# A change to a kernel

A Trainium2 kernel in Tile. Each change is traced through the code before it is run; then its result is given, and at the end why.

## The inputs

From the reference program:

~~~python
D_MODEL = 1024
BATCH = 1
SEQ = 256
DEPTH = 2
GRID_W = 64
CTX_LEN = 256
N_EVEN = (DEPTH + 1) // 2
N_ODD = DEPTH // 2
D_FF = 4 * D_MODEL
N_MOD = 6
EPS = 1e-6
F32 = jnp.float32
MLA_HEADS = 8
MLA_NOPE = 64
MLA_ROPE = 32
MLA_V = 64
MLA_QK = MLA_NOPE + MLA_ROPE
MLA_Q_RANK = 3 * D_MODEL // 8
MLA_KV_RANK = D_MODEL // 4
ROPE_THETA = 10000.0
Q_BLOCK = 128
GLA_HEADS = 4
GLA_DK = 64
GLA_DV = 128
GLA_GATE_RANK = 16
GLA_GATE_NORM = 16.0
GLA_CHUNK = 64
GDN_HEADS = 8
GDN_DK = 64
GDN_DV = 128
GDN_CONV = 3
GDN_CHUNK = 64
EVEN_SPLITS = (MLA_Q_RANK, MLA_KV_RANK, MLA_ROPE,
               GLA_HEADS * GLA_DK, GLA_HEADS * GLA_DK, GLA_HEADS * GLA_DV, GLA_HEADS * GLA_DV,
               2 * GLA_GATE_RANK)
EVEN_IN = 2240
MIX_WIDTH = MLA_HEADS * MLA_V + GLA_HEADS * GLA_DV
GDN_QKV = 2 * GDN_HEADS * GDN_DK + GDN_HEADS * GDN_DV
ODD_SPLITS = (GDN_QKV, GDN_HEADS * GDN_DV, 2 * GDN_HEADS, 2 * GDN_HEADS)
ODD_IN = 3104
GDN_WIDTH = GDN_HEADS * GDN_DV
HEAD_DIM = 64
def setup_inputs(seed=0):
    out = dict(first_inputs(seed))
    for name, value in second_inputs(seed + 1).items():
        if name != "x":
            out[name + "_2"] = value
    return out
def setup_inputs(seed=0):
    import zlib
    import numpy as np
    out = dict(_drawn_inputs(seed))
    spreads = {}
    factors = {'mla_q_norm': 8.0,
     'mla_kv_norm': 6.1,
     'gla_gate_bias': 5.291,
     'gla_o_norm': 4.798,
     'gdn_o_norm': 3.016,
     'mem_norm_2': 4.318,
     'b_gate_r_2': 42.192,
     'b_gate_i_2': 8.0,
     'sinks_2': 11.147,
     'norm_kv_2': 8.0}
    for name, (base, spread) in spreads.items():
        noise = np.random.default_rng([zlib.crc32(name.encode()), seed]).standard_normal(out[name].shape)
        drawn = base * np.exp(spread * noise) if base else spread * noise
        out[name] = jnp.asarray(drawn.astype(out[name].dtype))
    for name, factor in factors.items():
        out[name] = (out[name] * factor).astype(out[name].dtype)
    return out
~~~

## The kernel

This version passes the check below. Parts that the changes do not touch are left out, as marked.

~~~python
import numpy as np
import concourse.bass as bass
import concourse.tile as tile
from concourse import mybir
F32 = mybir.dt.float32
F32R = mybir.dt.float32r
I32 = mybir.dt.int32
BF16 = mybir.dt.bfloat16
AF = mybir.ActivationFunctionType
ALU = mybir.AluOpType
AX = mybir.AxisListType
PSUM = bass.MemoryType.PSUM
# ... lines 13 to 92 left out
def make_consts():
# ... lines 94 to 96 left out
    inv = np.float32(10000.0) ** (-np.arange(0, 16, 2, dtype=np.float32) / np.float32(16))
# ... lines 98 to 106 left out
    same = (j // 64) == (i // 64)
# ... lines 108 to 156 left out
def host_arrays(i):
# ... lines 158 to 203 left out
    ar["gr"] = np.ascontiguousarray(cat([i["w_gate_r_2"][0], i["w_gate_i_2"][0]], 0).transpose(1, 0, 2).reshape(128, 1536))
# ... lines 205 to 212 left out
class Kern:
    def __init__(self, tc, aps, dump=None, stop=None):
        self.tc, self.nc, self.aps = tc, tc.nc, aps
        self.dump_cb, self.stop = dump, stop
        self.hold = []
        nc = tc.nc
        self.V, self.A, self.G, self.T, self.S = nc.vector, nc.scalar, nc.gpsimd, nc.tensor, nc.sync
    def dump(self, name, tiles):
        if self.dump_cb is not None:
            for i, t in enumerate(tiles):
                self.dump_cb(f"{name}_{i}", t)
# ... lines 224 to 233 left out
    def mm_ps(self):
        return self.pmm.tile([128, 512], F32, tag="mm", name="mm")
# ... lines 236 to 241 left out
    def units(self, n, name, dt=F32):
        return [self.unit(f"{name}{i}", dt) for i in range(n)]
# ... lines 244 to 247 left out
    def ftiles(self, n, name, R, dt=F32):
        if R == 512:
            return self.units(n, name, dt)
        us = self.units((n + 1) // 2, name, dt)
# ... lines 252 to 262 left out
        st = self.pwst.tile([128, 1024], F32, tag="wst", name="wst")[:, :cols]
        self.S.dma_start(st, ap)
        hi = self.pws.tile([128, 1024], F32R, tag="whi", name="whi")[:, :cols]
# ... lines 266 to 272 left out
        T = self.T
# ... lines 274 to 280 left out
        T = self.T
# ... lines 282 to 286 left out
    def side_by_side(self, ws, ks, ah, al, R):
        ks = range(ks) if isinstance(ks, int) else ks
        out = [self.mm_ps()[:, :R] for _ in ws]
        self.k_tiles(ws, ks, ah, al, out, True, True)
        return out
    def k_tiles(self, ws, ks, ah, al, out, first, last, paired=False):
        for n, k in enumerate(ks):
            for i, ((hi, lo), ps) in enumerate(zip(ws, out)):
# ... lines 295 to 299 left out
    def proj_tm(self, ap, ah, al, ntt, emit):
        ps = [self.mm_ps() for _ in range((ntt + 1) // 2)]
# ... lines 302 to 310 left out
        V = self.V
# ... lines 312 to 320 left out
    def rstd_cols(self, accs, n, R=256):
        nb = R // 128
        cp = self.sm_ps()
        for tb in range(nb):
            for i, a in enumerate(accs):
# ... lines 326 to 329 left out
    def bcast_rows(self, y):
        nb = y.shape[-1]
        bc = self.sm_ps()
        for tb in range(nb):
            self.T.matmul(bc[:, tb * 128:(tb + 1) * 128], lhsT=y[:, tb:tb + 1].to_broadcast([128, 128]),
                          rhs=self.ident, start=True, stop=True)
        return bc[:, :nb * 128]
# ... lines 337 to 343 left out
    def sq_accs(self, accs, src, f, eng, s=slice(0, 256)):
        if len(accs) == f // 7:
            accs.append(self.unit("acc"))
# ... lines 347 to 350 left out
    def body(self, es):
        tc, nc = self.tc, self.nc
        V, A, G, S = self.V, self.A, self.G, self.S
# ... lines 354 to 357 left out
        self.pu = pool("units", 43)
# ... lines 359 to 373 left out
        with tc.tile_pool(name="ada", bufs=2) as self.pada:
# ... lines 375 to 378 left out
            self.fillers = [self.ada_steps(0, range(16, 48 - 8), (0, 1), crow, [self.V])]
# ... lines 380 to 384 left out
            self.fillers = [self.ada_steps(0, range(48 - 8, 48), (0, 1), crow, [self.V]), self.ada_steps(1, range(16), (0, 1), crow, [self.V]), self.ada_steps(1, range(16, 48), (0,), crow, [self.V])]
            norm = self.mlp(0, None, None, 512, norm, (1, 1))
        self.dump("hL0", [h[:, f] for h in self.hs for f in range(8)])
# ... lines 388 to 393 left out
        self.fillers, self.sides = [self.memory_prep()], [self.memory_kv(l) for l in range(2)]
        acc = self.residual_out("dout", mix, 1, 2, 256, fills=2)
        self.drain(1)
# ... lines 397 to 400 left out
        self.dump("x1", [self.h[:, f] for f in range(8)])
# ... lines 402 to 404 left out
    def prep_c(self):
        A, S, aps = self.A, self.S, self.aps
        A.dma_start(self.vecs, aps["vecs"])
        row, one = self.units(4, "crow"), self.unit("one")
# ... lines 409 to 413 left out
        for n in range(4):
            ps, t = self.mm_ps(), self.tmp()
# ... lines 416 to 419 left out
    def ada_first(self, crow):
        V, A, T, S = self.V, self.A, self.T, self.S
        o = VEC_OFF["c"][0]
        cv = self.vecs[:, o:o + 16]
        t, col = self.small(32, "nwp")[:, :16], self.pc.tile([128, 8, 2], F32, name="cst")
        A.activation(t, cv, AF.Tanh, scale=0.5)
        V.scalar_tensor_tensor(t, t, 1.0, cv, ALU.add, ALU.mult)
        V.tensor_scalar(col, t.rearrange("p (b k) -> p k b", b=2), 0.5, None, ALU.mult)
        ps, pt = [self.mm_ps(), self.mm_ps()], "t" in 'kkkkhc.kkk.k.ttA.wttttttrrrrwT....' and self.mm_ps()
        rings = [{"s": self.pst, "w": self.pwst}[x] for x in 'sssswwww']
        rest = self.ada_steps(0, (12, 13, 14, 15), (0, 1), crow, [self.V, self.G], [{"s": self.pst, "w": self.pwst}[x] for x in 'ssssssss'])
        k = n = 0
        self.ready = []
        for c in 'kkkkhc.kkk.k.ttA.wttttttrrrrwT....':
            if c == "k":
                w = rings[k].tile([128, 1024], F32, tag="wst", name="adas")
                S.dma_start(w, self.aps["adas"][k])
                for i in range(2):
                    T.matmul(ps[i][0:2], lhsT=col[:, k], rhs=w[:, 512 * i:512 * i + 512], start=k == 0, stop=k == 7)
                k += 1
            elif c == "h":
                S.dma_start(self.h.rearrange("p t r -> p (t r)"), self.aps["xT"])
            elif c == "c":
                S.dma_start(self.hc.rearrange("p t r -> p (t r)"), self.aps["cT"])
            elif c == "r":
                next(rest)
            elif c == "w":
                self.ready.append(self.load_w(self.aps["ew"][len(self.ready)]))
            elif c == "t":
                w = self.unit("adat")
                S.dma_start(w, self.aps["adat"][n])
                T.matmul(pt[0:2], lhsT=col[:, n], rhs=w, start=n == 0, stop=n == 7)
# ... lines 452 to 455 left out
            elif c == "T":
                self.ada_cols([pt], self.mods[0][:, 4:8].unsqueeze(1), self.vec("adab0")[:, 4:8].unsqueeze(1))
            else:
                yield
    def ada_cols(self, ps, out, bias):
        n, cp = len(ps), self.sm_ps()
        for i, p in enumerate(ps):
# ... lines 463 to 469 left out
    def ada_steps(self, l, tiles, conds, crow, engs, rings=None):
        V, A, G = self.V, self.A, self.G
        for i, n in enumerate(tiles):
            w = (rings.pop(0) if rings else self.pwst).tile([128, 1024], F32, tag="wst", name="adaw")
# ... lines 474 to 484 left out
    def side(self, n):
        for _ in range(n):
            while self.sides:
                try:
                    next(self.sides[0])
# ... lines 490 to 492 left out
    def fill(self, n):
        for _ in range(n):
            while self.fillers:
                try:
                    next(self.fillers[0])
                    break
                except StopIteration:
                    self.fillers.pop(0)
    def by_turns(self, gens, turns):
        left = set(range(len(gens)))
        while left:
            for i in turns:
                if i in left:
                    try:
                        next(gens[i])
                        yield
                    except StopIteration:
                        left.discard(i)
    def drain(self, n):
        keep = len(self.fillers) - n
        while len(self.fillers) > max(keep, 0):
            self.fill(1)
    def mod(self, l, j):
        return self.mods[l][:, 8 * j:8 * j + 8, :]
    def memory_prep(self):
        memT = self.units(4, "memT")
# ... lines 519 to 523 left out
        self.mkT, self.mv = ([u.rearrange("p (t i) -> p t i", t=2) for u in self.units(2, n)] for n in ("mkT", "mv"))
# ... lines 525 to 533 left out
    def memory_kv(self, l):
        ah, al = self.mem
        mk, mv = self.aps[f"mk{l}"], self.aps[f"mv{l}"]
        for t in range(2):
            ps = self.mm_ps()[:, :256]
# ... lines 539 to 541 left out
        ps = self.mm_ps()
# ... lines 543 to 555 left out
    def norm_mod(self, n, l, accs, R, crow=None, sides=(0, 0, 0)):
        V, A = self.V, self.A
        if crow is not None:
            steps = self.ada_first(crow)
            next(steps)
            accs = self.sq_start()
            next(steps)
# ... lines 563 to 565 left out
        if crow is not None:
            next(steps)
        bc = self.bcast_rows(y)
# ... lines 569 to 572 left out
        def gains(fs):
            w = self.vec(f"n{n}_{l}")[:, fs].unsqueeze(2).to_broadcast([128, fs.stop - fs.start, nb])
# ... lines 575 to 578 left out
        for f in range(8):
            if crow is not None and (f == 0 or f > 3):
                next(steps)
                gains(slice(f, f + (1 if f else 4)))
            t = self.tmp(R)
            for b in range(nb):
                s = slice(256 * b, 256 * b + 256)
                V.tensor_tensor(t[:, s], self.hs[b][:, f], bc[:, s], ALU.mult)
                A.activation(t[:, s], t[:, s], AF.Identity, scale=g[:, f, b:b + 1], bias=sh[:, f, b:b + 1])
            self.split(t, ah[f], al[f])
        self.dump(f"ah{l}{n}", [t.bitcast(F32) for t in ah])
        self.dump(f"al{l}{n}", [t.bitcast(F32) for t in al])
        return ah, al
    def norm_halves(self, n, l, accs):
        V, A = self.V, self.A
        g = self.pc.tile([128, 8, 2], F32, name=f"gain{l}{n}")
        sh, sc = self.mod(l, 0 if n == 1 else 3), self.mod(l, 1 if n == 1 else 4)
        V.scalar_tensor_tensor(g, sc, 1.0, self.vec(f"n{n}_{l}").unsqueeze(2).to_broadcast([128, 8, 2]), ALU.add, ALU.mult)
        self.na = ah, al = self.units(8, "ah", F32R), self.units(8, "al", F32R)
        for b in (1, 0):
# ... lines 599 to 601 left out
            bc = self.bcast_rows(y)
            for f in range(8):
                t = self.tmp(256)
                V.tensor_tensor(t, self.hs[b][:, f], bc, ALU.mult)
# ... lines 606 to 608 left out
    def last_tiles(self, ws, kt, ah, al, emit, norm):
        ps = [self.mm_ps() for _ in ws]
        for b in (1, 0):
            s = slice(256 * b, 256 * b + 256)
            for i, w in enumerate(ws):
                self.gemm_fm(w, kt, [a[:, s] for a in ah], [a[:, s] for a in al], ps[i][:, s])
                emit(i + 8 - len(ws), b, ps[i])
                if b == 0 and i in (0, 1):
                    next(norm)
    def first_tiles(self, ws, norm):
        ah, al = self.na
        ps = [self.mm_ps() for _ in ws]
        for b in (1, 0):
# ... lines 622 to 629 left out
            for i, w in enumerate(ws):
                self.gemm_fm(w, 8, *a, ps[i][:, s])
                if i in (0, 1):
                    next(norm)
# ... lines 634 to 641 left out
    def residual_out(self, wname, mix, l, gate, R, cols=slice(0, 1024), norm=None, fills=0):
# ... lines 643 to 646 left out
        for f in range(4 if norm else 8):
            ps = self.mm_ps()[:, :R]
            self.gemm_fm(weights(f), k, *mix, ps)
            self.fill(fills)
# ... lines 651 to 654 left out
        self.dump(f"h_{wname}", [h[:, f] for h in self.hs for f in range(8)])
        return norm or accs
    def mlp(self, l, ah, al, R, norm=None, after=None, side_at=None):
        V, A, G = self.V, self.A, self.G
# ... lines 659 to 661 left out
        for q in range(4):
# ... lines 663 to 669 left out
            for f in range(8):
                if f < len(lead):
                    ps = lead[f]
                else:
                    ps = self.mm_ps()[:, :R]
                    self.gemm_fm(self.load_w(w1[8 * q + f]), 8, ah, al, ps)
                self.fill(int(f >= 1 * len(lead)) + int(R == 512 and q > 1) * (f % 4 == 0))
# ... lines 677 to 683 left out
            for f in range(4 if q == 3 and after else 8):
# ... lines 685 to 688 left out
                else:
                    ps = self.mm_ps()[:, :R]
                    self.gemm_fm(self.load_w(w2[8 * q + f]), 8, hh, hl, ps)
                if q < 3:
                    self.fill(1)
                self.add_residual(ps, f, gt, bs, accs, G if f < 6 else V)
        if after:
            self.drain(3)
# ... lines 697 to 700 left out
    def even_mixer(self, ah, al):
        V, A, G, T, S = self.V, self.A, self.G, self.T, self.S
# ... lines 703 to 706 left out
        ckh, ckl = self.units(2, "ckh", F32R), self.units(2, "ckl", F32R)
        cqh, cql = self.units(3, "cqh", F32R), self.units(3, "cql", F32R)
        kg = self.unit("kg")
        gq, gk, gv, gs = self.units(2, "gq"), self.units(2, "gk"), self.units(4, "gv"), self.units(4, "gs")
        lead = self.side_by_side(self.ready, 8, ah, al, 512)
        for t in range(14):
            if t == 10:
                for c in range(2):
                    self.proj_tm(self.aps["ewv"][2 * c:2 * c + 2], ah, al, 4,
                                 lambda tt, ps: A.copy(gv[tt][:, c * 256:c * 256 + 256], ps))
                    self.fill(3)
            if t < len(lead):
                ps = lead[t]
            else:
                ps = self.mm_ps()
                self.gemm_fm(self.load_w(ew[t]), 8, ah, al, ps)
                self.fill(1 + t % 2)
# ... lines 724 to 726 left out
            elif t < 5:
                self.split_scaled(ps, self.vec("qn")[:, t - 2:t - 1], cqh[t - 2], cql[t - 2])
# ... lines 729 to 741 left out
        ada, self.fillers = self.fillers[0], [gla]
# ... lines 743 to 745 left out
        for _ in gla:
# ... lines 747 to 749 left out
        for _ in ada:
            pass
        for _ in out:
# ... lines 753 to 760 left out
    def mla(self, ada, ck, cq, kg, acc_kv, acc_q, mh, ml):
        V, A, G, T, S = self.V, self.A, self.G, self.T, self.S
# ... lines 763 to 768 left out
        kr = self.unit("kr")
# ... lines 770 to 779 left out
        def project(g):
            qc, kc = self.units(4, "qc"), self.units(4, "kc")
# ... lines 782 to 837 left out
        def transposes(h):
            p = work.pop(h)
            pts = [None] * 3
            for n in (2, 0, 1):
                pt = self.sm_ps()
                for b in range(4):
                    kt, qt = 2 * n + b // 2, b % 2
                    src = p[qt][:, kt * 128:kt * 128 + 128] if n < 2 else p[2][:, qt * 256 + (kt - 4) * 128:qt * 256 + (kt - 4) * 128 + 128]
                    T.transpose(pt[:, b * 128:b * 128 + 128], src, self.ident)
                pts[n] = self.xunit("pT")
                A.copy(pts[n], pt) if n < 2 else V.tensor_copy(pts[n], pt)
# ... lines 849 to 859 left out
        for i in range(10):
# ... lines 861 to 870 left out
            if i % 2 == 0 and i > 0:
                po = outputs(i - 2)
                mh.append(self.unit("mh", F32R))
                ml.append(self.unit("ml", F32R))
                self.split(po, mh[-1], ml[-1])
            for _ in range(int('1111112111'[i])):
                next(ada, None)
            self.fill(int('0001211101'[i]))
    def gla(self, kg, gup, gq, gk, gv, gs, mh, ml):
        V, A, G, T, S = self.V, self.A, self.G, self.T, self.S
# ... lines 881 to 888 left out
        for d in range(2):
            for j in range(2):
                ps = self.mm_ps()
# ... lines 892 to 905 left out
        def states(j):
            qd, ki, st = qds[j], kis[j], sts[j]
            for d in range(2):
# ... lines 909 to 918 left out
                qdt = self.units(2, "qd")
# ... lines 920 to 932 left out
                pt = self.sm_ps()
                for blk in range(4):
                    T.transpose(pt[:, blk * 128:blk * 128 + 128], ke[:, blk * 128:blk * 128 + 128], self.ident)
                keT = self.units(2, "keT")
                for n in range(2):
                    G.memset(keT[n][64 - n * 64:128 - n * 64], 0.0)
                    A.copy(keT[n][n * 64:n * 64 + 64], pt[n * 64:n * 64 + 64])
                Sst = self.units(2, "Sst")
# ... lines 941 to 955 left out
                qd.append(qdt)
                ki.append(kit)
                st.append({c: Ss[n - 1] for n, c in enumerate(order) if n > 0})
                yield
        def outputs(j):
            qd, ki, st = qds[j], kis[j], sts[j]
            aa = []
            for hh in range(2):
                ad = []
                for d in range(2):
                    pa = self.mm_ps()
# ... lines 967 to 972 left out
                    ad.append(a)
                G.tensor_tensor(ad[0], ad[0], ad[1], ALU.add)
                aa.append(ad[0])
            yield
            x = self.small(32, "nwx")[:, :8]
            on = self.units(2, "on")
            for half in range(2):
                po = self.mm_ps()
# ... lines 981 to 1000 left out
            for hh in range(2):
                pt = self.sm_ps()
                for blk in range(4):
                    T.transpose(pt[:, blk * 128:blk * 128 + 128], on[blk // 2][:, ((blk % 2) * 2 + hh) * 128:((blk % 2) * 2 + hh) * 128 + 128], self.ident)
                t = self.tmp()
                V.scalar_tensor_tensor(t, pt, half_on, gs[2 * j + hh], ALU.mult, ALU.mult)
                mh.append(self.unit("mh", F32R))
                ml.append(self.unit("ml", F32R))
                self.split(t, mh[-1], ml[-1])
            yield
        parts = {"0": states(0), "1": states(1), "a": outputs(0), "b": outputs(1)}
        for c in '0000a111a1babb':
            next(parts[c])
            yield
    def odd_mixer(self, norm):
        V, A, G, T, S = self.V, self.A, self.G, self.T, self.S
        dw, pc = self.aps["dw"], self.pc
        def proj(t, R, lo_eng=None):
            if t < len(lead):
                return lead[t]
            ps = self.mm_ps()[:, :R]
# ... lines 1022 to 1044 left out
        def l2_bc(y, p, nb):
            bc, yb = self.sm_ps(), self.tmp(nb * 128)
            A.copy(yb.rearrange("p (n i) -> p n i", i=64), y[:, 2 * p * nb:2 * (p + 1) * nb].unsqueeze(2).to_broadcast([128, 2 * nb, 64]))
            for blk in range(nb):
                s = slice(blk * 128, blk * 128 + 128)
                T.matmul(bc[:, s], lhsT=yb[:, s], rhs=self.ident, start=True, stop=True)
            return bc[:, :nb * 128]
# ... lines 1052 to 1072 left out
        self.dump("Rw", [Rw])
        Rm = self.units(2, "Rm")
# ... lines 1075 to 1099 left out
        selh = self.units(2, "selh")
# ... lines 1101 to 1104 left out
        Vt = [self.units(4, f"Vt{g}") for g in range(2)]
        def values():
            def tiles(p, vT):
                for g in (1, 0):
                    pt = self.sm_ps()
                    for cl in range(4):
                        T.transpose(pt[:, cl * 128:cl * 128 + 128], vT[g][:, cl * 128:cl * 128 + 128], self.ident)
                    A.activation(Vt[g][p], pt, AF.Copy, scale=0.5)
            last = None
            for p in range(4):
                vT = self.units(2, "vT")
# ... lines 1116 to 1124 left out
        value_steps = values()
        kr = self.units(4, "kr")
        kps = self.sm_ps()
        for p in range(5):
            if p < 4:
                conv(proj(1 + p, 512, G if 'VVVV'[p] == 'G' else V), 4 + p, [(kr[p], slice(0, 512))], 2)
            if p > 0:
                l2_cols(kps, kr[p - 1], p - 1, 4)
        for _ in range(2):
            next(value_steps)
# ... lines 1135 to 1151 stand in the diff
        def decays(g, p):
            gbs, dds = [self.sm_ps()[:, :256] for _ in range(2)], [self.tmp(256) for _ in range(2)]
            for d in range(2):
                dp = slice(32 * d, 32 * d + 32)
                T.matmul(gbs[d], lhsT=selh[d][dp, p * 128:p * 128 + 128], rhs=Rw[dp, g * 256:g * 256 + 256], start=True, stop=True)
            for d in range(2):
                V.tensor_tensor(cv(dds[d]), cv(gbs[d]), gcol[:, 4 * g:4 * g + 4, d * 4 + p:d * 4 + p + 1].to_broadcast([128, 4, 64]), ALU.subtract)
            return list(zip(gbs, dds))
        def systems(g):
# ... lines 1161 to 1168 stand in the diff
                    gb, dd = both[d]
                    Dm, Db = self.tmp(256), self.tmp(256)
                    V.tensor_scalar(Dm, dd, 0.0, None, ALU.min if d == 0 else ALU.max)
                    A.activation(Dm, Dm, AF.Exp, scale=1.0 if d == 0 else -1.0)
                    G.tensor_tensor(cv(Db), cv(Dm), nbeta[:, 4 * g:4 * g + 4, n:n + 1].to_broadcast([128, 4, 64]), ALU.mult)
                    V.tensor_tensor(Us[g][:, n * 4:n * 4 + 4], cv(gr), cv(Db), ALU.mult)
                if p % 2:
                    yield
        def query_parts(qn):
            qd, qkD = (([[u[:, p * 256:p * 256 + 256] for p in range(4)] for u in (self.wide(nm), self.wide(nm))])
                       for nm in ("qd", "qkD"))
            self.qparts = qd, qkD
            for p in range(4):
                qk = self.mm_ps()[:, :256]
                for cl in range(4):
                    T.matmul(qk[:, cl * 64:cl * 64 + 64], lhsT=Kbd[0][p][:, cl * 128:cl * 128 + 128],
                             rhs=qn[p][:, cl * 64:cl * 64 + 64], start=True, stop=True)
                both = decays(0, p)
                for d in range(2):
                    gb, dd = both[d]
                    eg, Dm, qm = self.tmp(256), self.tmp(256), self.tmp(256)
                    A.activation(eg, gb, AF.Exp)
                    G.tensor_tensor(qd[d][p], qn[p], eg, ALU.mult)
                    V.tensor_scalar(Dm, dd, 0.0, None, ALU.min)
                    A.activation(Dm, Dm, AF.Exp)
                    V.tensor_tensor(cv(qm), cv(qk), self.con("mU" if d == 0 else "mL").unsqueeze(1).to_broadcast([128, 4, 64]), ALU.mult)
                    G.tensor_tensor(qkD[d][p], qm, Dm, ALU.mult)
                yield
# ... lines 1197 to 1201 left out
        def invert_blocks(g):
            UD, WD, WTD = (self.pd.tile([128, 1024], F32, tag=n, name=n) for n in ("UD", "WD", "WTD"))
            for h in range(2):
                for blk in range(2):
                    S.dma_start(UD[lanes(h, blk)].rearrange("q (a b) -> a q b", a=32), Us[g][quad(h, blk), :, blk * 32:blk * 32 + 32])
            L, W, pr = self.wide("L"), self.wide("W"), self.units(2, "pr")
            S.dma_start(L, UD)
            G.memset(W, 0.0)
            G.memset(W[:, ::33], 1.0)
            Lv, Wv = L.rearrange("p (a b) -> p a b", a=32), W.rearrange("p (a b) -> p a b", a=32)
            for a in range(31):
                n = 31 - a
                pv = pr[a % 2][:, :(a + 1) * n].rearrange("p (c b) -> p c b", b=n)
                (V if g else G).tensor_tensor(pv, Wv[:, 0:a + 1, a:a + 1].to_broadcast([128, a + 1, n]),
                                                             Lv[:, a, a + 1:32].unsqueeze(1).to_broadcast([128, a + 1, n]), ALU.mult)
                V.tensor_tensor(Wv[:, 0:a + 1, a + 1:32], Wv[:, 0:a + 1, a + 1:32], pv, ALU.add)
                yield
            S.dma_start(WD, W)
            WT = L
            V.tensor_copy(WT.rearrange("p (b a) -> p b a", b=32), W.rearrange("p (a b) -> p b a", a=32))
            S.dma_start(WTD, WT)
            inv[g] = WD, WTD
        def solve_factors(g):
            WD, WTD = inv[g]
            Ca, Cb = ([u.rearrange("p (q c) -> p q c", q=16) for u in self.units(2, n)] for n in ("Ca", "Cb"))
            for d in range(2):
                for h in range(2):
                    for blk in range(2):
                        ln = lanes(h, blk, d * 16, 16)
# ... lines 1231 to 1238 stand in the diff
            G.tensor_tensor(cb1, cb1,
                            bb.unsqueeze(3).to_broadcast([128, 4, 4, 32]), ALU.mult)
            XT = facs[g] = [self.units(4, f"XT{d}") for d in range(2)]
            qm = self.con("qm").unsqueeze(1).unsqueeze(3).to_broadcast([128, 4, 4, 32])
            for d in range(2):
                for p in range(4):
                    n = d * 4 + p
                    (G if p % 2 else V).tensor_tensor(XT[d][p].rearrange("p (c q r) -> p c q r", c=4, q=4),
                                                      Ca[d][:, p * 4:p * 4 + 4].unsqueeze(2).to_broadcast([128, 4, 4, 32]), qm, ALU.mult)
                pp = [self.mm_ps(), self.mm_ps()]
# ... lines 1249 to 1256 left out
                pq = [self.mm_ps(), self.mm_ps()]
# ... lines 1258 to 1261 left out
                for h in range(2):
                    o = quad(h, d)
                    for p in range(4):
                        dst = XT[d][p].rearrange("p (c m) -> p c m", c=4)[o, :, h * 64 + 32 - 32 * d:h * 64 + 64 - 32 * d]
# ... lines 1266 to 1272 left out
        def transposed_keys(g):
            Ktk = self.units(4, "Ktk")
            for p in range(4):
                pt = self.sm_ps()
                for cl in range(4):
                    T.transpose(pt[:, cl * 128:cl * 128 + 128], Kbd[g][p][:, cl * 128:cl * 128 + 128], self.ident)
# ... lines 1279 to 1293 stand in the diff
        for p in range(5):
            if p < 4:
# ... lines 1296 to 1302 stand in the diff
            for t in range(8):
                ps = proj(17 + t, 256, G if 'VGVGVGVV'[t] == 'G' else V)
                A.activation(gs[t], ps, AF.Tanh, scale=0.5)
                V.scalar_tensor_tensor(gs[t], gs[t], 1.0, ps, ALU.add, ALU.mult)
                if t == 0:
                    qy = l2_rstd(qps, 16)
                if 2 <= t < 6:
# ... lines 1310 to 1336 stand in the diff
                last = g == 0 and s == 3
                cls = [s, 3 - s]
                kss = [slice(cl * 128, cl * 128 + 128) for cl in cls]
                prs = [slice(p * 128, p * 128 + 128) for p in range(4)]
                rr, ys, vss = [None] * 2, [None] * 2, [None] * 2
                for d in range(2):
                    c, ks, S0 = 4 * g + cls[d], kss[d], St[d]
# ... lines 1344 to 1346 left out
                    kS, r = self.mm_ps(), self.tmp()
                    for p in range(4):
                        T.matmul(kS[:, prs[p]], lhsT=Kbd[g][p][:, ks], rhs=S0[:, prs[p]], start=True, stop=True)
# ... lines 1350 to 1353 left out
                for d in range(2):
                    c, ks = 4 * g + cls[d], kss[d]
                    ys[d] = y = self.mm_ps()
                    for p in range(4):
                        T.matmul(y[:, prs[p]], lhsT=XT[d][p][:, ks], rhs=rr[d][p], start=True, stop=True)
# ... lines 1359 to 1371 left out
                S1s = list(St)
                if not last:
                    for d in range(2):
                        c, ks, S0 = 4 * g + cls[d], kss[d], St[d]
                        sS, S1 = self.mm_ps(), self.unit("S1")
                        for p in range(4):
                            T.matmul(sS[:, prs[p]], lhsT=Ktk[p][:, ks], rhs=vss[d][:, prs[p]], start=True, stop=True)
# ... lines 1379 to 1385 left out
                if g == 0:
                    for d in range(2):
                        cl, S0 = cls[d], St[d]
                        xs = slice(cl * 64, cl * 64 + 64)
# ... lines 1390 to 1394 left out
                                T.matmul(po[hp, prs[p]], lhsT=qkD[d][p][hp, xs], rhs=ys[d][hp, prs[p]], start=False, stop=True)
                        for po, hp in zip(pos, hps):
                            if s < 2:
                                A.copy(oo[cl][hp], po[hp])
                            else:
# ... lines 1400 to 1412 stand in the diff
            sq = self.tmp()
            A.activation(sq, oo[c], AF.Square)
            V.tensor_reduce(x[:, 4 * c:4 * c + 4], sq.rearrange("p (n v) -> p n v", n=4), AX.X, ALU.add)
        V.tensor_scalar(x, x, 1.0 / 128, EPS, ALU.mult, ALU.add)
        y = self.newton(x, 16)
# ... lines 1418 to 1427 left out
        for p in range(4):
            pt, t = self.sm_ps(), self.tmp()
            for c in range(4):
                T.transpose(pt[:, c * 128:c * 128 + 128], oo[c][:, p * 128:p * 128 + 128], self.ident)
            pv = pt.rearrange("v (c h i) -> v h c i", c=4, h=2)
# ... lines 1433 to 1437 left out
    def final_norm(self, accs):
# ... lines 1439 to 1441 left out
        bc = self.bcast_rows(y)
        self.side(1)
        fs = self.folds("mpre0")
        for f in range(8):
            h = self.h[:, f]
            self.V.scalar_tensor_tensor(h, h, self.vec("fin")[:, f:f + 1], bc, ALU.mult, ALU.mult)
# ... lines 1448 to 1452 left out
    def squares(self, tiles=range(8), done=()):
        out = []
        for f in tiles:
            if f % 2 == 0:
                self.sq2 = self.tmp()
            out.append(self.sq2[:, (f % 2) * 256:(f % 2) * 256 + 256])
# ... lines 1459 to 1469 left out
    def rstd_bc(self, accs):
        self.hold = []
        y = self.rstd_cols(accs, 1024)
        bc = self.unit("bc")[:, :256]
        self.A.copy(bc, self.bcast_rows(y))
        return y, bc
    def second_block(self, acc, a):
        V, S = self.V, self.S
# ... lines 1478 to 1481 left out
        self.dump("hb0", [self.h[:, f] for f in range(8)])
        acc, akv, a = self.ffn(0, acc, a, ("nkv", "mpre1"))
        bc, *kv = self.shared_kv(akv, acc)
        mix, first = self.swa_mixer(a, bc, kv)
        acc, a = self.post_norm("out1", 8, lambda f: [(self.aps["out1"][f], 8)], mix, "mpost1", first=first, folds=("fpre1",))
        self.dump("hb1", [self.h[:, f] for f in range(8)])
        self.ffn(1, acc, a, ())
    def lead_out(self, name, n, ks, mh, ml):
        ws = [self.load_w(self.aps[name][f]) for f in range(n)]
        banks = [self.mm_ps() for _ in range((n + 1) // 2)]
        out = [banks[f // 2][:, (f % 2) * 256:(f % 2) * 256 + 256] for f in range(n)]
        self.k_tiles(ws, ks, mh, ml, out, True, False, True)
        return ws, out, [k for k in range(8) if k not in ks]
    def post_norm(self, name, kt, weights, a, w, last=False, sides=(0, 0, 0), first=None, folds=()):
        V, A, G = self.V, self.A, self.G
# ... lines 1497 to 1502 left out
        for f in range(8):
            ps = lead[f] if f < len(lead) else self.mm_ps()[:, :256]
            k0 = 0
            ws = weights(f) if f >= len(lead) else []
            for n, (ap, k) in enumerate(ws):
# ... lines 1508 to 1515 left out
        bc = self.bcast_rows(y)
        self.side(sides[2])
        accs, fs = [], self.folds(*folds)
        for f in range(8):
            h = self.h[:, f]
            V.scalar_tensor_tensor(mx[f], mx[f], self.vec(w)[:, f:f + 1], bc, ALU.mult, ALU.mult)
# ... lines 1522 to 1534 left out
    def ffn(self, l, acc, a, folds):
        V, A, G = self.V, self.A, self.G
# ... lines 1537 to 1539 left out
        y, bc = self.rstd_bc(acc)
        def proj(n):
            if n < len(lead):
                return lead[n]
            ps = self.mm_ps()[:, :256]
            self.gemm_fm(self.load_w(self.aps[f"fin{l}"][n]), 8, ah, al, ps)
            return ps
        for f in range(22):
            pg = proj(2 * f)
            g, t, u = self.tmp(256), self.tmp(256), self.tmp(256)
            V.tensor_mul(g, pg, bc)
# ... lines 1551 to 1553 left out
            V.scalar_tensor_tensor(u, pu, 0.5, bc, ALU.mult, ALU.mult)
            G.tensor_tensor(u, u, g, ALU.mult)
            self.split(u, fh[f], fl[f])
        return self.post_norm(f"fo{l}", 22, lambda f: [(self.aps[f"fo{l}"][f, k][:, :n * 128], n) for k, n in enumerate((8, 8, 6))],
                              (fh, fl), f"fpost{l}", last=l == 1, sides=(1, 0, 9), folds=folds)
    def lru_mixer(self, a, accs):
        V, A, G, T = self.V, self.A, self.G, self.T
        gr = self.units(3, "gr")
        for n in range(3):
            self.S.dma_start(gr[n], self.aps["gr"][:, n * 512:n * 512 + 512])
        kc, kn, hb = self.lru_consts()
        wa = self.aps["wa"]
        cw, cb = self.vec("cw2"), self.vec("cb2")
        pairs = [self.units(3, n) for n in ("lx", "lt", "li", "le")]
# ... lines 1568 to 1570 left out
        y, bc = self.rstd_bc(accs)
        def proj(n, eng=None):
            if n in lead:
                return lead[n]
            ps = self.mm_ps()[:, :256]
# ... lines 1576 to 1578 left out
        mem = self.memory_attention(0, self.memory_queries(lambda t: proj(6 + t), bc), mh[6:], ml[6:])
        for k in range(6):
            ps = proj(k)
            if k == 3:
                next(mem)
            xr = self.tmp(256)
            V.tensor_mul(xr, ps, bc)
# ... lines 1586 to 1589 left out
            for b, o in enumerate((t[k], gi[k])):
                g = self.sm_ps()[:, :256]
                T.matmul(g, lhsT=gr[(6 * b + k) // 4][:, (6 * b + k) % 4 * 128:(6 * b + k) % 4 * 128 + 128], rhs=x[k], start=True, stop=True)
                A.activation(o, g, AF.Tanh, scale=0.5, bias=hb[:, 6 * b + k:6 * b + k + 1])
            A.activation(e[k], t[k], AF.Exp, scale=kn[:, k:k + 1], bias=kn[:, k:k + 1])
            A.activation(t[k], t[k], AF.Tanh, scale=kc[:, k:k + 1], bias=kc[:, k:k + 1])
            V.scalar_tensor_tensor(gi[k], gi[k], 1.0, x[k], ALU.add, ALU.mult)
            if k == 9:
                next(mem)
        self.dump("mem0", [u.bitcast(F32) for u in mh[6:]])
        y = self.units(3, "ly")
        ss = []
        def roots():
            for n in range(3):
                ss.append(self.tmp())
# ... lines 1605 to 1616 left out
        def gate(k):
            g, x2 = x[k], self.tmp(256)
            V.tensor_mul(g, proj(8 + k, 'GGGVGG'[k] == "G" and G or V), bc)
# ... lines 1620 to 1627 left out
        for c in '0mr21ab4AcB35LCDEF':
            if c == "r":
                roots()
            elif c == "m":
                next(mem)
# ... lines 1633 to 1641 left out
    def lru_consts(self):
        V, A, G = self.V, self.A, self.G
# ... lines 1644 to 1647 left out
        e, s, s2, p, kc, kn = (self.pc.tile([128, 6], F32, name=f"lc{n}") for n in range(6))
# ... lines 1649 to 1659 left out
        V.tensor_scalar(kc, lam, -1.0, 0.0, ALU.mult, ALU.max)
        V.scalar_tensor_tensor(kc, p, 2.0, kc, ALU.mult, ALU.add)
        V.tensor_scalar(kn, kc, -4.0, None, ALU.mult)
        V.tensor_scalar(kc, kc, 2.0, None, ALU.mult)
        return kc, kn, hb
    def memory_queries(self, proj, bc):
        q = self.ftiles(2, "mq", 256)
        for t in range(2):
            self.V.tensor_mul(q[t], proj(t), bc)
        return q
    def memory_attention(self, l, q, mh, ml):
        V, A, T = self.V, self.A, self.T
# ... lines 1672 to 1674 left out
        def scores(t):
            ss = [self.mm_ps() for _ in range(2)]
            for qt in range(2):
                for par, hp in enumerate(hps):
# ... lines 1679 to 1692 left out
        def outputs(t):
            pts = []
            for par in range(2):
                pt = self.mm_ps()
                for b in range(4):
                    mt, qt = b // 2, b % 2
                    T.transpose(pt[:, b * 128:b * 128 + 128], ptile[t, par][:, qt * 256 + mt * 128:qt * 256 + mt * 128 + 128], self.ident)
                pts.append(self.xunit("pT"))
                A.copy(pts[-1], pt)
            for mt in range(2):
                for par, hp in enumerate(hps):
# ... lines 1704 to 1713 left out
    def partial_rope(self, ps, bc, out):
        V, G = self.V, self.G
# ... lines 1716 to 1718 left out
        self.T.matmul(sw, lhsT=self.con("perm16"), rhs=x, start=True, stop=True)
# ... lines 1720 to 1722 left out
    def shared_kv(self, a, accs):
        k, v = self.units(1, "sk")[0], self.units(1, "sv")[0]
        lead = self.side_by_side([self.load_w(self.aps["sk"][t], self.G) for t in range(2)], 8, *a, 256)
        y, bc = self.rstd_bc(accs)
        for t, ps in enumerate(lead):
# ... lines 1728 to 1731 left out
    def swa_mixer(self, a, bc, kv):
        V, A, G, T = self.V, self.A, self.G, self.T
# ... lines 1734 to 1776 left out
        def outputs(tg, qt):
            sc = work.pop((tg, qt))
            pts = {}
            for kt in range(1 + qt):
                for par in range(2):
                    pt = self.mm_ps()[:, :384]
# ... lines 1783 to 1828 left out
~~~

## The check

Each version is built for the chip and then run in the instruction-level simulator with its race detector on. The run must end, and the outputs must be finite and agree with the reference within bounds. A version can fail by a data race, a semaphore race, a deadlock, NaN or inf, wrong values, a read of memory that it has not written, or a refusal by the build. The simulator fills memory that was never written with NaN and refuses most reads of bytes that still belong to an earlier tile. Tile gives a tile its slot at its first write; tiles of one tag take their slots in the order in which the code first writes them, while other ready work may be reordered; a deadlock over slots is found when the kernel is built. The race detector takes semaphore waits and drains, with what follows from them, as order. Queue order serves between TensorE's matmuls and transposes, except in the row-tile case below; on another engine it does not order a compute instruction's write after an earlier compute instruction's read, whatever the distance. It also counts as data races, when nothing orders them, two engines on one PSUM bank and 32-partition quadrant, reads included; two matmuls from different row tiles of one tiling mode into one bank and quadrant; and two Pool instructions in which different Q7 cores both read or both write the same 16 partitions, the cores being counted from each operand's start partition. A wait on an engine's compute instruction covers its earlier compute instructions. Most reads of SBUF or PSUM bytes last written under another tensor's name are refused, padding included.

## Change 1, to the kernel above

~~~diff
--- before.py
+++ after.py
@@ -1135,17 +1135,17 @@
         ky = l2_rstd(kps, 32)
         for _ in range(0):
             next(value_steps)
-        Kbd = [self.units(4, f"Kbd{g}") for g in range(2)]
         for p in range(4):
-            bc = l2_bc(ky, p, 4)
-            V.tensor_mul(kr[p], kr[p], bc)
-            for g in (1, 0):
+            V.tensor_mul(kr[p], kr[p], l2_bc(ky, p, 4))
+        Kbd = [None, None]
+        def block_keys(g):
+            Kbd[g] = self.units(4, f"Kbd{g}")
+            for p in range(4):
                 G.memset(Kbd[g][p], 0.0)
                 v = Kbd[g][p].rearrange("p (c m) -> p c m", c=4)
                 for h in range(2):
                     hp = slice(h * 64, h * 64 + 64)
                     A.copy(v[hp, :, h * 64:h * 64 + 64], kr[p][hp, g * 256:g * 256 + 256].rearrange("p (c i) -> p c i", c=4))
-        self.dump("kn", kr)
         Us = [self.hc.rearrange("p t r -> p (t r)").rearrange("p (q b) -> p q b", q=32), self.px.tile([128, 32, 64], F32, tag="Uc", name="Uc", bufs=1)]
         def cv(x):
             return x.rearrange("p (c i) -> p c i", c=4)
@@ -1161,8 +1161,9 @@
             for p in range(4):
                 gr = self.mm_ps()[:, :256]
                 for cl in range(4):
-                    T.matmul(gr[:, cl * 64:cl * 64 + 64], lhsT=Kbd[g][p][:, cl * 128:cl * 128 + 128],
-                             rhs=kr[p][:, g * 256 + cl * 64:g * 256 + cl * 64 + 64], start=True, stop=True)
+                    for h in range(2):
+                        kc = kr[p][h * 64:h * 64 + 64, g * 256 + cl * 64:g * 256 + cl * 64 + 64]
+                        T.matmul(gr[h * 64:h * 64 + 64, cl * 64:cl * 64 + 64], lhsT=kc, rhs=kc, start=True, stop=True)
                 both = decays(g, p)
                 for d in range(2):
                     n = d * 4 + p
@@ -1231,8 +1232,6 @@
                         S.dma_start(Ca[d][quad(h, blk)], (WD if d == 0 else WTD)[ln].rearrange("q (r c) -> r q c", r=32))
                         S.dma_start(Cb[d][quad(h, blk)], (WTD if blk == 0 else WD)[ln].rearrange("q (r c) -> r q c", r=32))
             yield
-            for _ in gates:
-                self.fill(2)
             cs = slice(4 * g, 4 * g + 4)
             bb = beta[:, cs, 4:8].rearrange("p c n -> p n c")
             cb1 = Ca[1].rearrange("p (n c) r -> p n c r", n=4)
@@ -1279,15 +1278,20 @@
                 A.copy(Ktk[p], pt)
             return Ktk
         inv = {}
-        for g in (1, 0):
-            for n, _ in enumerate(systems(g)):
-                for _ in range((1, 1, 1, 1)[2 * (1 - g) + n]):
-                    next(value_steps)
-                self.fill((6, 6, 6, 6)[2 * (1 - g) + n])
-            self.fillers.append(invert_blocks(g))
-        self.fillers = [self.by_turns(self.fillers, (0, 1))]
+        St, facs, solver = [None, None], [None, None], [solve_factors(0), solve_factors(1)]
+        for _ in systems(1):
+            next(value_steps)
+        self.fillers = [invert_blocks(1)]
+        for _ in systems(0):
+            next(value_steps)
+            self.fill(6)
+        block_keys(1)
         for _ in value_steps:
-            self.fill(4)
+            self.fill(6)
+        while 1 not in inv:
+            self.fill(1)
+        next(solver[1])
+        self.fillers = [invert_blocks(0)]
         qr = self.units(2, "qr")
         qn = [qr[p // 2][:, (p % 2) * 256:(p % 2) * 256 + 256] for p in range(4)]
         qps = self.sm_ps()
@@ -1296,7 +1300,9 @@
                 conv(proj(13 + p, 256, G if 'VGVG'[p] == 'G' else V), p, [(qn[p], slice(0, 256))], 1)
             if p > 0:
                 l2_cols(qps, qn[p - 1], p - 1, 2)
-            self.fill(4)
+            if p == 1:
+                Ktk = transposed_keys(1)
+            self.fill(2)
         gs = self.ftiles(8, "gs", 256)
         def gates():
             qy = None
@@ -1310,27 +1316,13 @@
                     V.scalar_tensor_tensor(qn[t - 2], qn[t - 2], 0.125, l2_bc(qy, t - 2, 2), ALU.mult, ALU.mult)
                 yield
         gates = gates()
-        for _ in range(5):
+        for _ in solver[1]:
             next(gates)
-            self.fill(4)
-        while 1 not in inv:
-            self.fill(1)
-        St = [None, None]
+            self.fill(2)
         qd = qkD = oo = None
-        facs, solver = [None, None], [solve_factors(0), solve_factors(1)]
         for g in (1, 0):
-            Ktk = transposed_keys(g)
-            for _ in solver[g]:
-                pass
             XT = facs[g]
-            if g == 1:
-                parts = query_parts(qn)
-            for _ in range(0):
-                next(parts, None)
-            self.dump(f"XT{g}", XT[0] + XT[1])
             if g == 0:
-                for _ in parts:
-                    pass
                 qd, qkD = self.qparts
                 oo = self.units(4, "oo")
             for s in range(4):
@@ -1400,13 +1392,28 @@
                                 V.tensor_add(oo[cl][hp], oo[cl][hp], po[hp])
                 St = S1s
                 if g == 1:
-                    for i in (1, 2, 2, 3, 3):
-                        if i == s:
-                            self.drain(1)
-                            next(solver[0], None)
-                if g == 1 and s < 3:
-                    for _ in range((0, 1, 1, 2)[1 + s]):
-                        next(parts, None)
+                    for _ in range(2):
+                        next(gates, None)
+                        self.fill(4)
+                    if s == 1:
+                        block_keys(0)
+            if g == 1:
+                for _ in gates:
+                    self.fill(3)
+                self.drain(1)
+                next(solver[0])
+                parts = query_parts(qn)
+                for _ in range(2):
+                    next(parts)
+                Ktk = transposed_keys(0)
+                next(solver[0])
+                next(parts)
+                next(solver[0])
+                next(parts)
+                for _ in solver[0]:
+                    pass
+                for _ in parts:
+                    pass
         self.dump("oo", oo)
         x = self.small(32, "nwx")[:, :16]
         for c in (1, 2, 0, 3):
~~~

### Trace

**1. The diff, hunk by hunk.**
- Hunk 1: the eight `Kbd` units built at once become `block_keys(g)`, four units per call. `kr` is still scaled in place, and the `kn` dump goes.
- Hunk 2: the gram `gr` in `systems` becomes 64-row, 64-column matmuls on `kr` halves, in an `mm` bank.
- Hunk 3: `for _ in gates` leaves `solve_factors`.
- Hunk 4: `solver` is created early. The order becomes systems(1), invert(1), systems(0), `block_keys(1)`, values, then `next(solver[1])` (Ca, Cb), then invert(0).
- Hunk 5: `transposed_keys(1)` moves into the query conv loop at p == 1.
- Hunk 6: `for _ in solver[1]` interleaves with `next(gates)`. The old calls at the top of the g loop go.
- Hunk 7: inside g == 1, two gates run per s, with `block_keys(0)` at s == 1. Afterwards come the remaining gates, `drain`, `solver[0]`, `query_parts` and `transposed_keys(0)`.

**2. Is the new gram legal and equal?**
For h=0, `kc` is `kr[p][0:64, ...]`, [64,64], with output `gr[0:64]`: row tile 0, column tile 0, quadrants 0 and 1. For h=1, the rows and outputs are 64:128, quadrants 2 and 3. Different row tiles do share a bank, but never a quadrant, which is the unit the race rule names. Each matmul has `start=True, stop=True`, so clearing written bits (the Trainium skill's PSUM page: bits, not data, per bank and quadrant) loses no sum. The old product with block-diagonal `Kbd` gave K_h^T K_h in rows h*64, the same value. Both operands are F32 SBUF slices starting at the same partition. Nothing is wrong here.

**3. Who writes each name before its first read?**
`systems` no longer reads `Kbd`. `transposed_keys(1)` reads `Kbd[1]`, filled by `block_keys(1)` earlier. `Kbd[0]` is filled at g=1, s=1; it is read by `query_parts` and `transposed_keys(0)` after s=3. `St`, `facs` and `solver` exist before use. `solve_factors(1)` reads `inv[1]` after `while 1 not in inv`. `solver[0]` reads `inv[0]` after `drain(1)`. `gates` is local and no longer read in the solver. `qn` is scaled in gates 2 to 5, and `query_parts` starts after all gates. Data flow holds.

**4. Generator counts.**
`systems` yields at p=1 and p=3, so four `next(value_steps)` in all, as before. The yields of `solve_factors` beyond the first fall in left-out lines, so the bare `next(gates)` and `next(solver[0])` counts cannot be confirmed.

**5. Do the units still fit? First, a model tested on the old code.**
`self.pu = pool("units", 43)`. The body of `unit` is left out; one shared tag with 43 slots is taken as its meaning. `norm_halves` makes `ah` and `al`: 8 + 8 = 16 units, read by every `proj` up to the last gate. After the old gates ended, the first XT stage held Vt 8, Kbd 8, Ktk 4, Ca/Cb 4, XT 8, qr 2, gs 4 (`ftiles(8, "gs", 256)` is four units) and selh 2, which is 40, plus Rw if that is a unit, 41. This fits 43, with the 16 already released.

Earlier in the old code, at Ktk: ah/al 16, Vt 8, Kbd 8, qr 2, gs 3 (t = 0 to 4) and selh 2 make 39, and Ktk brings 43, before Ca/Cb. The later writes might then wait. The pending projections for t = 5, 6, 7 need three `mm` banks and no unit to run their matmuls, so they can be scheduled ahead, finish reading ah/al, and release 16 slots. Only after them came the first XT write. The model agrees with a passing build.

**6. The new code at Ktk.**
At p == 1 of the query loop, these are held:
- ah/al 16, since proj 15, 16 and 17 to 24 are all ahead.
- Vt 8, read in the g loop.
- kr 4, since `block_keys(0)` reads `kr` at g=1, s=1.
- Kbd[1] 4.
- Ca/Cb 4, awaiting the rest of solver[1].
- qr 1 and selh 2.

That is 39, and pr of invert(0) makes 41 until the inversion ends. Ktk needs 4. Once pr is released, 39 + 4 = 43: just full if Rw is not a unit. Then `qr[1]`, first written at p = 2, would be the 44th. Does anything release one first? This step depends on selh and Rw counts, so the next place is counted without them.

**7. The new code at the first XT writes.**
`for _ in solver[1]` resumes after Ca/Cb. Before `gates` is advanced once, it writes `XT[0][p]` for p = 0..3. Counted from printed lines only: ah/al 16 + Vt 8 + kr 4 + Kbd[1] 4 + Ktk 4 + Ca/Cb 4 + qr 2 = 42. One slot is left at most for four XT tiles; the total would be 46, and 48 with selh.

Can some slot come free ahead of XT[0][1]?
- Ca and Cb: Ca is read by the XT products themselves, including those for d=1, so it cannot be released; if only Cb were released, it would still be a matter of 2 units, and its readers come after this point.
- kr: last read in `block_keys(0)`, which follows the first write of `Kbd[0]`, a unit behind XT in tag order.
- Kbd[1], Vt[1] and Ktk: read in the g=1 recurrence, which needs XT.
- Vt[0]: read in g=0.
- qr: read by `query_parts`, later still.
- ah/al: released only when the eight projections 17 to 24 have run.

**8. Can the eight gate projections run ahead, as three did before?**
Each takes a bank from `mm_ps()`. Its evacuation is `A.activation(gs[t], ps, ...)`. `gs[0]` is first written after XT[0], so it is blocked behind it in tag order, and so are all four gs units. No bank can therefore be released by that path. Eight unevacuated `mm` tiles would need all eight PSUM banks, while `sm_ps` holds at least one, and `qps` is live until gate 0. Also, `pp` and `pq` in the solver and later `ys` take `mm` tiles between gates, in code order. The last projection cannot complete, so ah/al stay. This holds whatever number of yields the hidden solver lines contain.

**9. The cycle.**
XT[0] waits for a slot. The slot waits for ah/al. Those wait for the last gate projections, which wait for `mm` banks. The banks wait for writes to `gs`, which wait behind XT in the tag's order. It closes on every schedule and is found when the kernel is built.

**10. Remaining places.**
The Pool memsets of `Kbd` and the Act copies after them touch fresh units under tracked dependencies. `block_keys(0)` after s=1 reads unmodified `kr`. `Us[0]` in `self.hc` is used as before. Removing dumps changes no order. No race shows.

**11. Weighing.**
Numerics and ordering look sound. The unit pool does not: moving `for _ in gates` past XT keeps 16 ah/al units alive, and `kr` stays as well, against an unchanged 43. The only reservation is the left-out body of `unit`. The forecast is a slot deadlock at build.

Verdict before the run: it deadlocks (chance of passing: 13 in 100).

### Result

The version deadlocked.

~~~text
DeadlockException: Deadlock detected!
Tile whi_7962 (needed by I-7964, InstTensorCopy from kernel.py::256) is waiting for a slot of tag 'whi' (without tag= or offset=, a tile's tag is its name) of pool 'ws' (bufs=4); all of that tag's slots are held by whi_7611, whi_7689, whi_7808, whi_7855.
Tile wst_9149 (needed by I-9150, InstDMACopy from kernel.py::264) is waiting for a slot of tag 'wst' (without tag= or offset=, a tile's tag is its name) of pool 'wst' (bufs=5); all of that tag's slots are held by wst_7960, wst_8007, wst_8125, wst_9046, wst_9104.
Tile Ktk3_7334 (needed by I-7358, InstTensorCopy from kernel.py::1278) is waiting for a slot of tag 'u' of pool 'units' (bufs=43); all of that tag's slots are held by Ca0_7210, Ca1_7211, Cb0_7212, Cb1_7213, Kbd10_7049, Kbd11_7050, Kbd12_7051, Kbd13_7052, Ktk0_7331, Ktk1_7332, Ktk2_7333, Rw_6295, Vt00_6343, Vt01_6344, Vt02_6345, Vt03_6346, Vt10_6347, Vt11_6348, Vt12_6349, Vt13_6350, ah0_5902, ah1_5903, ah2_5904, ah3_5905, ah4_5906, ah5_5907, ah6_5908, ah7_5909, al0_5910, al1_5911, al2_5912, al3_5913, al4_5914, al5_5915, al6_5916, al7_5917, kr0_6351, kr1_6352, kr2_6353, kr3_6354, qr0_7230, selh0 [cut]
If the tiles on a line above must be live at the same time, raise bufs= for their tag or give some of them another tag.
  line 1831, in kernel: with tile.TileContext(nc) as tc:
~~~

## Trying a fix

Steps 6 to 9 found it. The 'u' line lists all 43 slots, its end cut: sixteen ah/al, Rw and qr0 among them, and Ktk3 waits, ahead of XT. The pending gate projections keep ah/al, so they must finish before Kbd[1], Ktk and XT; Ca/Cb can then stay early.

~~~diff
--- before.py
+++ after.py
@@ -1286,5 +1286,4 @@
             next(value_steps)
             self.fill(6)
-        block_keys(1)
         for _ in value_steps:
             self.fill(6)
@@ -1301,6 +1300,4 @@
             if p > 0:
                 l2_cols(qps, qn[p - 1], p - 1, 2)
-            if p == 1:
-                Ktk = transposed_keys(1)
             self.fill(2)
         gs = self.ftiles(8, "gs", 256)
@@ -1317,6 +1314,9 @@
                 yield
         gates = gates()
+        for _ in gates:
+            self.fill(2)
+        block_keys(1)
+        Ktk = transposed_keys(1)
         for _ in solver[1]:
-            next(gates)
             self.fill(2)
         qd = qkD = oo = None
@@ -1393,12 +1393,8 @@
                 St = S1s
                 if g == 1:
-                    for _ in range(2):
-                        next(gates, None)
-                        self.fill(4)
+                    self.fill(8)
                     if s == 1:
                         block_keys(0)
             if g == 1:
-                for _ in gates:
-                    self.fill(3)
                 self.drain(1)
                 next(solver[0])
~~~

Through the gates the count is ah/al 16, Vt 8, kr 4, Ca/Cb 4, qr 2, selh 2, Rw 1, gs 4 and pr 2, which is 43. With ah/al gone, Kbd[1], Ktk and XT bring it to 41, or 43 with pr. At s == 1, Kbd[0] fits once the older S1 pair is released. The totals are tight, and a fault in the late solver[0] and query_parts order may have been hidden, but a pass is likelier. Chance of passing: 72 in 100.

The patched version passed the check.

The run confirms that deferring `block_keys(1)` and Ktk behind all gates lets the slots fit; it was not run on a chip, and no hunk was tested alone. The patch cures the fault, but gives up the overlap of the gates with `solver[1]` and the g == 1 recurrence. The cause's "must finish before Kbd[1], Ktk and XT" is too strong: the kernel before the change wrote Ktk after five gates. The forecast's totals take left-out lines to create no further units.

## Why change 1 failed

The rule stands under "The check": slots are given at first write, in code order within a tag. A stalled Ktk3 therefore also stops every later unit. Projection 15 goes to qr[1] and the gate results go to gs, all first written after Ktk3, so the readers that would free ah/al do not all finish. The message shows ah/al still held; how a blocked result holds up a projection is inferred, since of the tiles between them it lists only 'whi' and 'wst'.

Before the change, Ktk came after five gates. Only three projections were left, which could likely run without a new unit and free sixteen. `for _ in gates` came before the XT writes.

On a chip. The build stops while the instructions are being ordered, so no program exists and nothing reaches a chip.

The trace in hindsight. The verdict and the mechanism were right; the tile that blocks first was not.

Step 9, "XT[0] waits for a slot": the message names Ktk3, an earlier write. Step 6 was closest: its 39 recounts correctly, but "just full if Rw is not a unit" fell on the wrong side. Rw holds a slot, so 40 + 4 = 44 and Ktk3 stops before `qr[1]`.

Step 5, "Ktk brings 43": with Rw it is 44 while ah/al live; its escape through three projections still explains the pass.

Step 7's 42 recounts correctly, yet that point is never reached. Step 11 names the move of `for _ in gates` past XT, but the build already stops at Ktk. The patched version puts all gates ahead of both; that both moves had to be mended was not tested.

Step 9's wait on `mm` banks was a guess; the message lists 'whi' and 'wst'. Step 5's reading of `unit` is borne out by the shared tag 'u'. Step 11's "Numerics and ordering look sound" held for the patched version, and the bare `next(solver[0])` calls that step 4 left open ran through in it.

To carry over. When work is moved among tiles of one shared tag, count the live tiles at each first write that the move affects, not only at the largest later group. Then ask whether the readers that would free a slot need a tile first written behind it.
